# A change to a kernel

A Trainium2 kernel in raw Bass. Each change is traced through the code before it is run; then its result is given, and at the end why.

## The inputs

From the reference program:

~~~python
D_MODEL = 1024
BATCH = 1
SEQ = 1024
DEPTH = 2
DEC_BATCH = 8
DEC_SEQ = 1
PAST_LEN = 4096
PAGE_SIZE = 128
MIX_W = D_MODEL
MLA_V = 128
MLA_W = D_MODEL // 2
MLA_HEADS = MLA_W // MLA_V
MLA_NOPE = 128
MLA_ROPE = 64
MLA_QK = MLA_NOPE + MLA_ROPE
Q_LORA = (3 * D_MODEL) // 8
KV_LORA = D_MODEL // 4
ROPE_THETA = 10000.0
ATTN_SCALE = MLA_QK ** -0.5
Q_BLOCK = 128
RWKV_W = D_MODEL // 4
RWKV_HEAD = 64
RWKV_HEADS = RWKV_W // RWKV_HEAD
DECAY_LORA = 64
ICLR_LORA = 64
SHIFT_W = 3 * RWKV_W + DECAY_LORA + ICLR_LORA
GN_EPS = 64e-5
GM_W = D_MODEL // 4
GM_GROUPS = 4
GM_GROUP_W = GM_W // GM_GROUPS
CHUNK = 128
IN_SPLITS = (Q_LORA, KV_LORA, MLA_ROPE, MLA_W, SHIFT_W, RWKV_W, GM_W, GM_W, GM_W)
IN_W = Q_LORA + KV_LORA + MLA_ROPE + MLA_W + SHIFT_W + RWKV_W + 3 * GM_W
RMS_EPS = 1e-6
kernel_name = "hybrid_mla_rwkv7_gmlp_step"
F32 = jnp.float32
~~~

The reference program's inputs, by name, type and shape:

~~~text
x_prompt: float32 [1, 1024, 1024]
x_sample: float32 [8, 1, 1024]
c_prompt: float32 [1, 1024]
c_sample: float32 [8, 1024]
cache_ckv: float32 [2, 320, 128, 256]
cache_kpe: float32 [2, 320, 128, 64]
page_table: int32 [8, 32]
state_wkv: float32 [2, 8, 4, 64, 64]
state_shift: float32 [2, 8, 896]
w_ada: float32 [2, 1024, 3072]
b_ada: float32 [2, 3072]
norm_pre_g: float32 [2, 1024]
norm_post_g: float32 [2, 1024]
w_in: float32 [2, 1024, 3136]
q_norm_g: float32 [2, 384]
kv_norm_g: float32 [2, 256]
w_uq: float32 [2, 384, 4, 192]
w_uk: float32 [2, 256, 4, 128]
w_uv: float32 [2, 256, 4, 128]
rw_mu: float32 [2, 896]
rw_w0: float32 [2, 256]
rw_w_decay_up: float32 [2, 64, 256]
rw_a0: float32 [2, 256]
rw_w_a_up: float32 [2, 64, 256]
rw_k_k: float32 [2, 256]
rw_k_a: float32 [2, 256]
rw_r_k: float32 [2, 4, 64]
rw_lnx_g: float32 [2, 256]
rw_lnx_b: float32 [2, 256]
gm_ln_g: float32 [2, 256]
gm_ln_b: float32 [2, 256]
gm_w_s: float32 [2, 4, 128, 128]
gm_b_s: float32 [2, 4, 128]
w_out: float32 [2, 1024, 1024]
~~~

## The kernel

This version passes the check below. Parts that the changes do not touch are left out, as marked.

~~~python
import itertools
from contextlib import ExitStack
import numpy as np
import concourse.bass as bass
from concourse import mybir
F32 = mybir.dt.float32
I32 = mybir.dt.int32
ALU = mybir.AluOpType
ACT = mybir.ActivationFunctionType
AX = mybir.AxisListType
P = 128
D = 1024
KT = D // P
S = 1024
NS = 8
T = S + NS
NT = S // P
DEPTH = 2
# ... lines 19 to 21 left out
PAGES, PAGE = 32, 128
# ... lines 23 to 26 left out
CH = T // 3
# ... lines 28 to 39 left out
BLOCKS = ([(f"q{i}", i * 128, 128) for i in range(3)]
# ... lines 41 to 44 left out
          + [(f"gg{i}", 2880 + i * 128, 128) for i in range(2)]
# ... lines 46 to 48 left out
def constants():
# ... lines 50 to 74 left out
    for t in range(9):
        pos = (t * P + i if t < NT else np.full(P, PAGES * PAGE)).astype(np.float32)
        ang = pos[:, None] * inv[None, :]
# ... lines 78 to 81 left out
def bass_hybrid_trunk(nc, a):
    with ExitStack() as ctx:
# ... lines 84 to 94 left out
        PB = ctx.enter_context(nc.psum_tensor("PB", [P, 8, 512], F32))
        R0 = sb("R0", [P, 8 * T])
        R1 = sb("R1", [P, 4096])
        RB = sb("RB", [P, 25792])
        R2, R3 = RB[:, 0:10 * T], RB[:, 10 * T:10 * T + 15416]
        R4 = sb("R4", [P, 7 * (T + 1)])
        WUQ = sb("WUQ", [P, 2304])
        CST = sb("CST", [P, NCONST])
        cT = sb("cT", [P, KT, 9])
        vec = sb("vec", [P, NV_])
        modT = sb("modT", [P, 24, 9])
        sc1 = sb("sc1", [P, KT, 9])
# ... lines 107 to 120 left out
        sm2 = sb("sm2", [P, 176])
# ... lines 122 to 125 left out
        mixT = R0[:].rearrange("p (k t) -> p k t", t=T)
        hT = R2[:, 0:8 * T].rearrange("p (k t) -> p k t", t=T)
        xt = RB[:, 8 * T:8 * T + 9 * D].rearrange("p (t d) -> p t d", d=D)
# ... lines 129 to 161 left out
        ORD = [0, 1, 2, 3, 4, 5, 8, 6, 7]
        rows = lambda t: P if t < NT else NS
        LAST = ORD[8]
        EDGE = ["s_vec", "s_mw0", "s_mw1", "s_mw2", "s_mw3", "s_x", "s_xh", "shift_full", "mw_used", "am_done", "mt_full", "mod_ready",
                "ss_done", "ms_ready", "rx_ready", "xn_ready", "tr_full", "tr_act", "tr_dve", "cp_ready", "s_y0", "s_y1", "s_y2",
                "om_full", "om_done", "mn_full", "mn_done", "cs_done", "vr_full", "ve_done", "sd_done", "gn_done", "o_full", "os_done",
                "om_ready", "or_ready", "ot_done", "y_done", "s_wo0", "s_wo1", "s_wo2", "s_wo3", "s_wo4", "s_gate", "s_or", "s_uv", "clear_done"]
# ... lines 169 to 192 left out
        def shift_weights(sp, m, k, to):
            sp.dma_start(to, a["w_ada"][m:m + 1, :, k, 0:2048].rearrange("o p c -> (o p) c")).then_inc(s_mw[k // 2], 16)
        def first_weights(sp, m):
            sp.dma_start(wkv_in, a["w_kv"][m:m + 1].rearrange("o p (k c) -> (o p) k c", k=KT)).then_inc(s_wkv, 16)
            for i in range(2):
                sp.dma_start(ring[:, i], a["w_in"][m:m + 1, :, i].rearrange("o p k c -> (o p) k c")).then_inc(win_in[i], 16)
            for k in range(KT):
# ... lines 200 to 202 left out
        def shifts(pe, k, w):
            for n in range(4):
                mm = pe.matmul(PB[32 * n:32 * n + 32, 5, :], cP[:, k, :], w[:, n * 512:(n + 1) * 512],
                               start=(k == 0), stop=(k == KT - 1), skip_group_check=True)
            return mm
        def turn_rows(pe, hf, k):
            for j in range(4):
                tr = pe.transpose(PB[:, TB[k % 4], j * P:(j + 1) * P], xt[:, hf * 4 + j, k * P:(k + 1) * P], ident)
            tr.then_inc(tr_full, 1)
        def turn_sample(pe):
            for k in range(KT):
                pe.transpose(PB[:, 4, k * NS:(k + 1) * NS], xt[0:NS, NT, k * P:(k + 1) * P], ident[0:NS, 0:NS])
# ... lines 215 to 235 left out
        def scaled_rows(dve, t):
            n = rows(t)
            dve.tensor_scalar(xt[0:n, t, :], xt[0:n, t, :], rx[0:n, t:t + 1], None, ALU.mult).then_inc(xn_ready, 1)
        first_ada = ada + [R0[:, 4128:6176], R0[:, 6176:8224]]
        with nc.Block() as block:
            @block.sync
            def _(sp):
                sp.dma_start(cT[:], a["cT"]).then_inc(s_c, 16)
                sp.dma_start(xt[:, 0:4, :], a["x_prompt"][0:512].rearrange("(t p) d -> p t d", p=P)).then_inc(s_x, 16)
                sp.dma_start(CST[:], a["consts"]).then_inc(s_xh, 16)
                sp.dma_start(xt[:, 4:8, :], a["x_prompt"][512:1024].rearrange("(t p) d -> p t d", p=P)).then_inc(s_xh, 16)
                sp.dma_start(xt[0:NS, NT, :], a["x_sample"]).then_inc(s_xh, 16)
                for k in range(KT):
# ... lines 249 to 254 left out
            def _(pe):
# ... lines 256 to 263 left out
                for k in range(KT):
# ... lines 265 to 271 left out
                for k in range(KT):
# ... lines 273 to 285 left out
            def _(dve):
# ... lines 287 to 293 left out
                dve.tensor_scalar(ms, ss, 1.0 / D, 1e-6, ALU.mult, ALU.add).then_inc(ms_ready, 1)
# ... lines 295 to 310 left out
            def _(act):
# ... lines 312 to 315 left out
                for t in ORD:
# ... lines 317 to 319 left out
                    sq = act.activation((RB[0:n, t * D:(t + 1) * D] if t < NT else RB[0:n, 17472:17472 + D]), xt[0:n, t, :], ACT.Square, accum_out=ss[0:n, t:t + 1])
                sq.then_inc(ss_done, 1)
                for k in range(KT):
# ... lines 323 to 333 left out
        for layer in range(DEPTH):
            lay = slice(layer, layer + 1)
# ... lines 336 to 398 left out
            def load(sp, q, freed=0):
                regs = [sp.alloc_register(f"page{layer}_{q}_{j}") for j in range(8)]
# ... lines 401 to 422 left out
            last32 = slice(T - 32, T)
# ... lines 424 to 432 left out
            rows = lambda t: P if t < NT else NS
            cols = lambda t: slice(t * P, t * P + rows(t))
            chunk = lambda c: slice(c * CH, (c + 1) * CH)
            pairbank = lambda x, s: PB[:, 3 * s + x, 0:QT]
            def part(b, hf, s):
                n, lo = BLOCKS[b][0], hf * HT + s * QT
# ... lines 439 to 441 left out
                if n[0] == "g":
                    return mixT[:, f, lo:lo + QT]
# ... lines 444 to 446 left out
            JOBS = [("gv", 8), ("gvs", 0)] + [("gv", t) for t in range(8)] \
# ... lines 448 to 452 left out
            NI = NT * H
# ... lines 454 to 459 left out
            X = RB[:, 15464:15464 + 4 * T].rearrange("p (i t) -> p i t", t=T)
# ... lines 461 to 463 left out
            Lr, rL, mxr, nbr = (sm2[:, o:o + 32] for o in (0, 32, 64, 96))
            cmid, cend, e0 = (sm2[:, o:o + 2 * NCH].rearrange("p (f i) -> p f i", f=2) for o in (64, 96, 128))
            decs = sm2[:, 160:176].rearrange("p (f i) -> p f i", f=2)
# ... lines 467 to 479 left out
            halves = [(j, hf) for j in range(len(JOBS)) for hf in range(2) if JOBS[j][0] != "gvs"]
            halves[-3], halves[-2] = halves[-2], halves[-3]
            def feed(n):
                for _ in range(n):
                    j, hf = halves.pop(0)
                    plan.append(("F", j, hf))
                    if hf:
                        plan.append(("E", j, 0))
                    if hf and JOBS[j + 1:] and JOBS[j + 1][0] == "gvs":
# ... lines 489 to 495 left out
            left = len(halves) - 36
# ... lines 497 to 534 left out
            for t in range(NT):
# ... lines 536 to 542 left out
            assert not halves
            with nc.Block() as block:
                @block.sync
                def _(sp):
# ... lines 547 to 557 left out
                    for i in range(4, len(BLOCKS)):
# ... lines 559 to 566 left out
                        if i == 2 * NPAIR - 1:
                            sp.wait_ge(ckv_fin, 9)
                            sp.dma_start(a["ckv"][lay, 0:S].rearrange("o (t p) c -> p (o t) c", p=P), kvraw[:, 0:NT, 0:KVL]).then_inc(s_out, 16)
                            sp.dma_start(a["ckv"][lay, S:T].rearrange("o p c -> (o p) c"), kvraw[0:NS, NT, 0:KVL]).then_inc(s_out, 16)
                            sp.wait_ge(kpe_fin, 1)
                            sp.dma_start(a["kpe"][lay, 0:S].rearrange("o (t p) c -> p (o t) c", p=P), kpeo[:, 0:NT, 0:RP]).then_inc(s_out, 16)
                            sp.dma_start(a["kpe"][lay, S:T].rearrange("o p c -> (o p) c"), kpeo[0:NS, NT, 0:RP]).then_inc(s_out, 16)
# ... lines 574 to 596 left out
                def _(pe):
# ... lines 598 to 608 left out
                    def pair(m):
                        i, j = 2 * m, 2 * m + 1
                        W0, W1 = ring[:, i % 4], ring[:, j % 4]
                        pe.wait_ge(win_in[i % 4], 16 * (i // 4 + 1))
                        for s in range(2):
                            if m:
                                pe.wait_ge(st_act, 4 * m - 1 + s)
                            product(W0[:, 0:4], B11, 0, s, True).then_inc(st_full, 1)
                        pe.wait_ge(sum_done, 2 * m + 2)
                        for s in range(2):
                            if m:
                                pe.wait_ge(st_dve, 10 * m - 3 + s)
                            product(S2, T2, 1, s, True).then_inc(st_full, 1)
                        for s in range(2):
                            pe.wait_ge(st_act, 4 * m + 1 + s)
                            product(W0[:, 4:8], B21, 0, s, False).then_inc(st_full, 1)
                        for s in range(2):
                            pe.wait_ge(st_dve, 10 * m + 1 + s)
                            product(W1[:, 0:4], T3, 1, s, False).then_inc(st_full, 1)
                        if m == 0:
                            pe.wait_ge(gate_done, 1)
                        for s in range(2):
                            if m:
                                pe.wait_ge(st_dve, 10 * m - 1 + s)
                            product(S1, T1, 2, s, True).then_inc(st_full, 1)
                        pe.wait_ge(win_in[j % 4], 16 * (j // 4 + 1))
                        for s in range(2):
                            pe.wait_ge(st_dve, 10 * m + 3 + s)
                            product(W1[:, 4:8], T4, 1, s, False).then_inc(st_full, 1)
                        pe.wait_ge(sum_done, 2 * m + 3)
                        for s in range(2):
                            pe.wait_ge(st_dve, 10 * m + 5 + s)
                            product(S4, B22, 2, s, False).then_inc(st_full, 1)
                    pe.wait_ge(s_wkv, 16)
                    for t in range(9):
                        free_small("kv", t)
                        for k in range(KT):
                            if t < NT:
                                mm = pe.matmul(smlbank("kv", t)[:, 0:KVW], hT[:, k, cols(t)], wkv_in[:, k, :],
                                               start=(k == 0), stop=(k == KT - 1))
# ... lines 649 to 664 left out
                    pe.wait_ge(s_gw, 16 * KT)
                    for k in range(KT):
                        for c in range(4):
                            mm = pe.matmul(PB[32 * c:32 * c + 32, 5, 0:256], cP[:, k, :], gwt[k][:, c * 256:(c + 1) * 256],
                                           start=(k == 0), stop=(k == KT - 1), skip_group_check=True)
# ... lines 670 to 695 left out
                    def q_rotary(t):
                        free_small("qp", t)
                        for k in range(3):
                            mm = pe.matmul(smlbank("qp", t)[0:rows(t), 0:256], qd[:, k, cols(t)], wuq[:, k, 512:768],
# ... lines 700 to 708 left out
                    for m in range(NPAIR):
                        pair(m)
# ... lines 711 to 776 left out
                    for t in range(8):
# ... lines 778 to 780 left out
                        for k in range(2):
                            mm = pe.matmul(smlbank("v", t), ckvT[:, k, cols(t)], wuv[:, k, :], start=(k == 0), stop=(k == 1))
                        mm.then_inc(sm_full, 1)
                    def project(j, hf):
                        n, c = JOBS[j]
                        if hf == 0:
# ... lines 787 to 793 left out
                        for k in range(4 * hf, 4 * hf + 4):
                            if n == "gv":
                                w2 = ring[:, 0:2, k, :]
                                if c < NT:
                                    mm = pe.matmul(jobbank(j)[:, 0:256].rearrange("p (w c) -> p w c", w=2), hT[:, k, cols(c)], w2,
                                                   start=(k == 0), stop=(k == KT - 1))
# ... lines 800 to 807 left out
                            else:
                                mm = pe.matmul(jobbank(j)[:, 0:CH], ring[:, blkno[n] % 4, k, :], hT[:, k, chunk(c)],
                                               start=(k == 0), stop=(k == KT - 1))
                        if hf == 1:
# ... lines 812 to 885 left out
                    def sample_rows():
                        pe.wait_ge(z_done0, NT - 1)
# ... lines 888 to 918 left out
                def _(act):
                    def full(n):
                        act.wait_ge(big_full, bigno[n] + 1)
                    def latent_square(t):
                        act.wait_ge(kv_done, t + 1)
                        return act.activation(R0[:, 6 * T + (t % 8) * KVL:6 * T + (t % 8 + 1) * KVL], kvraw[:, t, 0:KVL], ACT.Square, accum_out=sskv[:, t:t + 1])
# ... lines 925 to 932 left out
                    def after(m):
# ... lines 934 to 937 left out
                        for b in (2 * m, 2 * m + 1):
                            n = BLOCKS[b][0]
                            f = int(n[-1])
                            if n[0] == "q":
                                act.activation(qsq[:, f, :], qd[:, f, :], ACT.Square)
                                act.activation(qd[:, f, :], qd[:, f, :], ACT.Identity, scale=vec[:, V_QN + f:V_QN + f + 1]).then_inc(qg_done, 1)
                            elif n[0] == "g":
                                act.activation(mixT[:, f, :], mixT[:, f, :], ACT.Silu).then_inc(qg_done, 1)
# ... lines 946 to 966 left out
                    def leave(j):
# ... lines 968 to 972 left out
                        if n[:2] == "rw":
                            to, fn = pT[:, f, 1 + c * CH:1 + (c + 1) * CH], ACT.Identity
                        elif n[:2] == "gu":
                            to, fn = uT[:, f, chunk(c)], ACT.Identity
                        elif n[:2] == "gg":
                            to, fn = mixT[:, 6 + f, chunk(c)], ACT.Identity
                        else:
                            to, fn = mixT[:, 4 + f, chunk(c)], ACT.Silu
                        act.activation(to, jobbank(j)[:, 0:CH], fn).then_inc(pj_free[j % 2], 1)
                    def exps(n):
# ... lines 983 to 990 left out
                        act.activation(pbuf(n), sbank(n), ACT.Exp, bias=nbr[:, n:n + 1], scale=scq[:, i:i + 1],
                                       accum_out=Lr[:, n:n + 1]).then_inc(ex_done, 1)
# ... lines 993 to 1001 left out
                    def unit(w, f, c):
# ... lines 1003 to 1009 left out
                        else:
                            to, v = (X, V_W0) if w == "w" else (A2, V_A0)
                            act.activation(to[:, f, chunk(c)], x, ACT.Sigmoid, bias=vec[:, v + f:v + f + 1]).then_inc(rr_done, 1)
# ... lines 1013 to 1022 left out
                    for what, n, x in plan:
# ... lines 1024 to 1035 left out
                        elif what == "sq":
                            act.wait_ge(mx_done, 2 + n)
                            act.activation(A2[:, n, :], q_(2 + n), ACT.Square, scale=vec[:, V_KK + n:V_KK + n + 1]).then_inc(ts_done, 1)
# ... lines 1039 to 1046 left out
                        elif what == "silu":
                            act.activation(mixT[:, 6 + n, :], mixT[:, 6 + n, :], ACT.Silu).then_inc(ea_done, 1)
                @block.gpsimd
                def _(pool):
# ... lines 1051 to 1097 left out
                    for f in range(2):
                        pool.wait_ge(ea_done, f + 5)
                        pool.tensor_tensor(mixT[:, 6 + f, :], mixT[:, 6 + f, :], uT[:, f, :], ALU.mult).then_inc(b_done, 1)
                @block.vector
                def _(dve):
# ... lines 1103 to 1116 left out
                    def pair(m):
                        i, j = 2 * m, 2 * m + 1
                        for s in range(2):
                            dve.wait_ge(st_act, 4 * m + 1 + s)
                            dve.wait_ge(st_full, 14 * m + 3 + s)
                            dve.tensor_tensor(part(i, 1, s), pairbank(1, s), part(j, 0, s), ALU.add).then_inc(st_dve, 1)
                        for s in range(2):
                            dve.wait_ge(st_full, 14 * m + 7 + s)
                            dve.tensor_tensor(part(j, 1, s), pairbank(1, s), part(j, 0, s), ALU.add).then_inc(st_dve, 1)
                        dve.drain()
                        for s in range(2):
                            dve.wait_ge(st_full, 14 * m + 9 + s)
                            dve.tensor_tensor(part(j, 1, s), pairbank(2, s), part(j, 1, s), ALU.add).then_inc(st_dve, 1)
                        if m + 1 < NPAIR:
                            weight_sums(m + 1)
                        for s in range(2):
                            dve.wait_ge(st_full, 14 * m + 11 + s)
                            dve.tensor_tensor(part(j, 0, s), pairbank(1, s), part(j, 0, s), ALU.add).then_inc(st_dve, 1)
                        for s in range(2):
                            dve.wait_ge(st_full, 14 * m + 13 + s)
                            dve.tensor_tensor(part(i, 1, s), pairbank(2, s), part(i, 1, s), ALU.add).then_inc(st_dve, 1)
                        if m + 1 < NPAIR:
                            last_sum(m + 1)
                    dve.memset(kvraw[:, 8, :], 0.0)
                    for t in range(9):
# ... lines 1142 to 1152 left out
                        if t < NT:
# ... lines 1154 to 1159 left out
                    for m in range(NPAIR):
                        pair(m)
                        if m == 0:
                            full("kvs", 0)
                            dve.tensor_copy(kvraw[0:NS, NT, :], smlbank("kvs", 0)[0:NS, 0:KVW]).then_inc(sm_free, 1)
# ... lines 1165 to 1209 left out
                    def turned(t):
                        full("qt", t)
                        to = slice(64 * (t % 2), 64 * (t % 2) + 64)
                        for w in range(2):
                            op = dve.tensor_copy(qpeT[to, :, w, t // 2, :], smlbank("qt", t)[64 * w:64 * w + 64, 0:256].rearrange("p (f c) -> p f c", f=2))
# ... lines 1215 to 1222 left out
                    for t in range(9):
                        full("kt", t)
                        k3 = smlbank("kt", t)[:, 0:384].rearrange("p (j c) -> p j c", j=3)
                        dve.tensor_copy(ckvT[:, :, cols(t)], k3[:, 0:2, 0:rows(t)])
                        if t == 8:
                            dve.tensor_copy(knt[:], k3[:, :, 0:NS])
                        dve.tensor_copy(kpeT[:, cols(t)], k3[:, 2, 0:rows(t)]).then_inc(sm_free, 1)
# ... lines 1230 to 1250 left out
                    def leave(j):
# ... lines 1252 to 1255 left out
                        if (n, t) == ("gv", NT):
# ... lines 1257 to 1259 left out
                        if n == "gvs":
                            t = NT
# ... lines 1262 to 1269 left out
                    def rows_normal(g):
                        dve.wait_ge(pw_done, 3)
                        for t in range(3 * g, 3 * g + 3):
                            last = dve.tensor_scalar(vraw[:, t, :], vraw[:, t, :], mv[:, t, 0:1], rv[:, t:t + 1], ALU.subtract, ALU.mult)
                        if g == 2:
                            last.then_inc(vn_dve, 1)
# ... lines 1276 to 1290 left out
                    def gated(u):
# ... lines 1292 to 1294 left out
                        m = mixT[:, h, i * P:(i + 2) * P]
# ... lines 1296 to 1351 left out
                    def mixing(t):
# ... lines 1353 to 1357 left out
                        dve.tensor_tensor(mixT[:, 6:8, cols(t)], mixT[:, 6:8, cols(t)], zt[:, t % 2], ALU.mult)
                    def sample_rows():
                        dve.wait_ge(z_full0, NT + 1)
# ... lines 1361 to 1364 left out
                        dve.tensor_tensor(mixT[:, 6:8, S:T], mixT[:, 6:8, S:T], zt[:, 0, :, 0:NS], ALU.mult)
# ... lines 1366 to 1466 left out
            gp = sm2[:, 80:152].rearrange("p (k c) -> p k c", c=9)
# ... lines 1468 to 1471 left out
            wo = RB[:, 0:8 * D].rearrange("p (k c) -> p k c", c=D)
# ... lines 1473 to 1477 left out
            mx16, L16, mxm = (sm2[:, o:o + 16] for o in (0, 16, 32))
            Lo2, mxo, fw, gl2, w2 = (sm2[:, o:o + 2] for o in (48, 50, 52, 54, 56))
            m1, nM, gl, rw, nmb = (sm2[:, o:o + 1] for o in (58, 59, 60, 61, 62))
            eo, we = (sm2[0:32, o:o + 1] for o in (64, 65))
            mxa, mxb = sm2[:, 74:75], sm2[:, 75:76]
            gm1, g128 = wsT[0:1, 2, 0:32], wsT[0:1, 1, :]
            sc_ = lambda h: PB[:, 2 * (h % 2):2 * (h % 2) + 2, 0:256]
            hp = (slice(0, 64), slice(64, 128))
# ... lines 1486 to 1493 left out
            DVE_PAIR = (
                "T02 T03 T04 MA T05 T06 H0 LV T07 T08 T09 Y1 T10 MX0 T11 G0 T12 D H1 Y2 T13 T14 T15 G1 T16 Y3 T17 T18 "
# ... lines 1496 to 1524 left out
            with nc.Block() as block:
                @block.sync
                def _(sp):
# ... lines 1528 to 1551 left out
                    sp.dma_start(wo[:, 0], dram("w_out")[:, 0]).then_inc(s_wo[0], 16)
                    sp.wait_ge(kt_used, NB * (NH - 1))
                    sp.dma_start(wo[:, 1], dram("w_out")[:, 1]).then_inc(s_wo[1], 16)
# ... lines 1555 to 1562 left out
                def _(pe):
                    qp = [slice(32 * q, 32 * q + 32) for q in range(4)]
                    heads = [(d, d // 2, d % 2, w) for d in range(4) for w in range(2)]
                    def prepare(p, n):
# ... lines 1567 to 1569 left out
                        at = lambda c, lo=0, w=HC: slice(p * P + c * HC + lo, p * P + c * HC + lo + w)
                        at1 = lambda c: slice(p * P + c * HC + 1, p * P + c * HC + HC + 1)
# ... lines 1572 to 1680 left out
                    for h, what, g in PE_PLAN:
# ... lines 1682 to 1721 left out
                        elif what == "WP":
                            pe.wait_ge(xe_done, NH - 1)
                            pe.wait_ge(s_wo[g], 16)
                            for hf in range(2):
                                pe.matmul(PB[:, hf, :], mixT[:, g, 0:P], wo[:, g, hf * 512:(hf + 1) * 512], start=(g == 0), stop=False)
                        elif what == "GT":
                            pe.wait_ge(st_done, 1)
                            for k in range(KT):
# ... lines 1730 to 1749 left out
                def _(act):
# ... lines 1751 to 1793 left out
                    for h, what, g in ACT_PLAN:
# ... lines 1795 to 1799 left out
                        elif what == "EX":
# ... lines 1801 to 1803 left out
                            act.activation(prb.rearrange("p (s q c) -> p q s c", s=8, q=2), sc_(h).rearrange("p q (s c) -> p q s c", s=8),
                                           ACT.Exp, bias=nmb, scale=SCALE, accum_out=L16[:, h:h + 1]).then_inc(xe_done, 1)
# ... lines 1806 to 1818 left out
                        elif what == "RT":
                            act.activation(sm2[:, 152:153], ones[:, 0:1], ACT.Sqrt)
# ... lines 1821 to 1825 left out
                def _(pool):
# ... lines 1827 to 1830 left out
                    def rowsum(to):
# ... lines 1832 to 1835 left out
                        then_next(pool.tensor_tensor(to.unsqueeze(2), stm[:, :, 0:1], stm[:, :, 1:2], ALU.add))
# ... lines 1837 to 1851 left out
                def _(dve):
# ... lines 1853 to 1869 left out
                    def prepare(p, n):
# ... lines 1871 to 1886 left out
                        elif n == "D":
# ... lines 1888 to 1950 left out
                            dve.tensor_reduce(Lo2, L16.rearrange("p (b f) -> p f b", f=2), AX.X, ALU.add)
                            dve.drain()
                            dve.wait_ge(cb_exp, 1)
                            dve.tensor_tensor(gl2, Lo2, fw, ALU.mult)
                            dve.drain()
                            dve.tensor_reduce(gl, gl2, AX.X, ALU.add)
                            dve.drain()
                            dve.tensor_tensor(gl[0:32], gl[0:32], eo, ALU.add).then_inc(cb_done, 1)
                        elif what == "FC" and g == 5:
                            dve.wait_ge(cb_full, 3)
                            dve.reciprocal(rw, PB[:, 5, 258:259])
                            dve.drain()
                            dve.tensor_scalar(w2, fw, rw, None, ALU.mult)
                            dve.tensor_tensor(we, eo, rw[0:32], ALU.mult)
                            dve.drain()
                            dve.wait_ge(ol_full, 1)
                            dve.wait_ge(s_kn, 16 * NS)
                            dve.tensor_scalar(osb, PB[:, 7, 0:KVL], w2[:, 0:1], None, ALU.mult)
                            dve.drain()
                            dve.scalar_tensor_tensor(osb, PB[:, 7, KVL:2 * KVL], w2[:, 1:2], osb, ALU.mult, ALU.add)
                            dve.drain()
                            dve.scalar_tensor_tensor(osb[0:32], knB, we, osb[0:32], ALU.mult, ALU.add).then_inc(os_ready, 1)
                        elif what == "FC" and g == 6:
                            dve.wait_ge(os_full, 1)
                            dve.tensor_copy(olat[:].rearrange("p r h b -> p r b h"), PB[:, 5, 0:64].rearrange("p (r b h) -> p r b h", r=2, h=H))
            s_y = [sem(f"s_y{i}") for i in range(3)]
            clear_done = sem("clear_done")
            om_full = sem("om_full")
            om_done = sem("om_done")
            mn_full = sem("mn_full")
            mn_done = sem("mn_done")
            cs_done = sem("cs_done")
            vr_full = sem("vr_full")
            ve_done = sem("ve_done")
            sd_done = sem("sd_done")
            gn_done = sem("gn_done")
            o_full = sem("o_full")
            os_done = sem("os_done")
            om_ready = sem("om_ready")
            or_ready = sem("or_ready")
            ot_done = sem("ot_done")
            y_done = sem("y_done")
            gg = R1[:, 1280:2304]
            gs = R1[0:NS, 2304:3328]
            csq = R1[:, 3328:3328 + 2 * CH].rearrange("p (s c) -> p s c", s=2)
            otmp = RB[:, 17472:19520].rearrange("p (s c) -> p s c", s=2)
            sqd = WUQ[:, 0:1024]
            sqx = WUQ[:, 1024:2048]
            sdv = RB[:, 21568:21568 + 2 * CH].rearrange("p (s c) -> p s c", s=2)
# ... lines 2000 to 2005 stand in the diff
            more = layer + 1 < DEPTH
            passing = [x for n, x in made.items() if n not in EDGE and n != "s_c"]
            late_ada = ada + ada[0:2]
            with nc.Block() as block:
                @block.sync
                def _(sp):
                    sp.dma_start(wo[:, 2:4], dram("w_out")[:, 2:4]).then_inc(s_wo[2], 16)
                    sp.dma_start(wo[:, 6:8], dram("w_out")[:, 6:8]).then_inc(s_wo[3], 16)
                    sp.dma_start(wo[:, 4:6], dram("w_out")[:, 4:6]).then_inc(s_wo[4], 16)
                    rows9 = a["scr"].rearrange("v b c -> (v b c)").rearrange("(r c) -> r c", c=D)[2:11]
                    sp.dma_start(gg, rows9[0:1].broadcast_to([P, D])).then_inc(s_gate, 16)
                    sp.dma_start(gs, rows9[1:9]).then_inc(s_gate, 16)
                    old = a["x_stream"][layer] if layer else None
                    sp.dma_start(xt[:, 0:NT, :], (old[0:S] if layer else a["x_prompt"]).rearrange("(t p) d -> p t d", p=P)).then_inc(s_x, 16)
                    sp.dma_start(xt[0:NS, NT, :], old[S:T] if layer else a["x_sample"]).then_inc(s_x, 16)
                    for t in ORD:
                        i = pos[t]
# ... lines 2023 to 2028 stand in the diff
                            for k in range(6):
                                shift_weights(sp, layer + 1, k, late_ada[k])
                            vectors(sp, layer + 1)
                        if more and i == 7:
                            sp.wait_ge(mw_used, 1)
                            for k in range(6, KT):
                                shift_weights(sp, layer + 1, k, late_ada[k])
                    if more:
                        sp.wait_ge(clear_done, 1)
                        sp.wait_ge(shift_full, 1)
# ... lines 2039 to 2045 stand in the diff
                        f, c = GU[u]
                        if u >= 2:
                            pe.wait_ge(mn_done, u - 1)
                        if u >= 4:
                            pe.wait_ge(om_done, 1)
                        pe.matmul(PB[:, 4 + u % 2, 0:CH], half, A3[:, f, c * CH:(c + 1) * CH], start=True, stop=True).then_inc(mn_full, 1)
                    def var(u):
                        if u >= 2:
                            pe.wait_ge(ve_done, u - 1)
                        pe.wait_ge(cs_done, u + 1)
                        pe.matmul(PB[:, 6 + u % 2, 0:CH], half, csq[:, u % 2, :], start=True, stop=True).then_inc(vr_full, 1)
                    def project(t, ks):
                        n = rows(t)
                        if t == 1 and ks[0] == 0:
# ... lines 2060 to 2065 stand in the diff
                            if t == 0:
                                pe.wait_ge(s_wo[wo_part(k)], 16)
                            for hf in range(2):
                                mm = pe.matmul(PB[0:n, 2 * (t % 2) + hf, :], mixT[:, k, cols(t)], wo[:, k, hf * 512:(hf + 1) * 512],
                                               start=(k == 0), stop=(k == 5))
                        if 5 in ks:
                            mm.then_inc(o_full, 1)
                    mean(0)
                    mean(1)
                    var(0)
                    var(1)
                    mean(2)
                    mean(3)
                    pe.wait_ge(s_or, 16)
                    for f in range(2):
                        pe.transpose(PB[:, 3, f * NS:(f + 1) * NS], orow[:, f * P:(f + 1) * P], ident[0:NS, 0:NS])
                    pe.wait_ge(s_uv, 16)
                    for h in range(H):
                        for r in range(2):
                            mm = pe.matmul(PB[:, 2, h * NS:(h + 1) * NS], wuv2[:, r, h * P:(h + 1) * P], olat[:, r, h, :], start=(r == 0), stop=(r == 1))
                    mm.then_inc(om_full, 1)
                    project(0, [2, 3])
                    var(2)
                    var(3)
                    project(0, [6, 7])
                    project(1, [0, 1, 2, 3])
                    project(0, [4, 5])
                    project(1, [6, 7, 4, 5])
                    mean(4)
                    mean(5)
                    project(2, [0, 1, 2, 3, 6, 7])
                    var(4)
# ... lines 2098 to 2104 stand in the diff
                            pe.wait_ge(gn_done, 6)
                            for k in range(KT):
                                for c in range(4):
                                    mm = pe.matmul(PB[32 * c:32 * c + NS, 4, 0:256], mixT[:, k, S:T], wo[:, k, c * 256:(c + 1) * 256],
                                                   start=(k == 0), stop=(k == KT - 1), skip_group_check=True)
                            mm.then_inc(o_full, 1)
                            if more:
                                pe.wait_ge(mn_done, 6)
                                pe.wait_ge(cp_ready, 1)
                                pe.wait_ge(s_mw[0], 32)
                                shifts(pe, 0, late_ada[0])
                                shifts(pe, 1, late_ada[1]).then_inc(mw_used, 1)
                    if more:
                        for k in range(2, KT):
                            if k % 2 == 0:
                                pe.wait_ge(s_mw[k // 2], 32)
# ... lines 2121 to 2126 stand in the diff
                            if k >= 4:
                                pe.wait_ge(tr_act if k % 2 == 0 else tr_dve, (k - 4) // 2 + 1)
                            turn_rows(pe, 0, k)
                            if k == 3:
                                turn_modulation(pe)
                        pe.wait_ge(os_done, pos[NT] + 1)
                        pe.wait_ge(xn_ready, 9)
                        for k in range(KT):
                            pe.wait_ge(tr_act if k % 2 == 0 else tr_dve, k // 2 + 3)
                            turn_rows(pe, 1, k)
                            if k == 3:
                                turn_sample(pe)
                @block.scalar
                def _(act):
                    def square(u):
                        f, c = GU[u]
                        act.wait_ge(mn_done, u + 1)
                        if u >= 2:
                            act.wait_ge(vr_full, u - 1)
                        act.activation(csq[:, u % 2, :], A3[:, f, c * CH:(c + 1) * CH], ACT.Square).then_inc(cs_done, 1)
                    def root(u):
                        act.wait_ge(ve_done, u + 1)
                        act.activation(sdv[:, u % 2, :], sdv[:, u % 2, :], ACT.Sqrt).then_inc(sd_done, 1)
                    def sums(t):
                        n = rows(t)
                        act.wait_ge(o_full, pos[t] + 1)
                        if t == NT:
# ... lines 2154 to 2159 stand in the diff
                        act.wait_ge(y_done, pos[e] + 1)
                        act.activation(sqx[0:rows(e), :], xt[0:rows(e), e, :], ACT.Square, accum_out=ss[0:rows(e), e:e + 1]).then_inc(ss_done, 1)
                    square(0)
                    square(1)
                    for u in (0, 1):
                        root(u)
                    for u in (2, 3):
                        square(u)
                    for u in (2, 3):
                        root(u)
                    for i, t in enumerate(ORD):
                        if i and more:
                            follow(ORD[i - 1])
                        sums(t)
                        if i == 1:
                            for u in (4, 5):
                                square(u)
                            for u in (4, 5):
                                root(u)
                    if more:
                        follow(LAST)
                        act.wait_ge(shift_full, 1)
                        act.activation(am, PB[:, 5, :], ACT.Identity).then_inc(am_done, 1)
                        act.wait_ge(mod_ready, 1)
                        act.drain()
                        for hf in range(2):
                            for k in (0, 2, 4, 6):
                                act.wait_ge(tr_full, 8 * hf + k + 1)
                                act.activation(hT[:, k, 512 * hf:512 * hf + 512], PB[:, TB[k % 4], :], ACT.Identity,
                                               bias=modT[:, k, 0:1], scale=sc1[:, k, 0:1]).then_inc(tr_act, 1)
                @block.gpsimd
                def _(pool):
                    def inverse_root(e):
                        pool.wait_ge(ms_ready, pos[e] + 1)
                        pool.tensor_tensor(rx[0:rows(e), e:e + 1], ms[0:rows(e), e:e + 1], mhalf[0:rows(e), 0:1], ALU.pow).then_inc(rx_ready, 1)
                    if more:
                        pool.dma_reset(span(passing))
                        pool.sem_clear(span(passing)).then_inc(clear_done, 1)
                    for t in ORD:
# ... lines 2199 to 2205 stand in the diff
                @block.vector
                def _(dve):
                    def centre(u):
                        f, c = GU[u]
                        x = A3[:, f, c * CH:(c + 1) * CH]
                        dve.wait_ge(mn_full, u + 1)
                        dve.scalar_tensor_tensor(x, PB[:, 4 + u % 2, 0:CH], -1.0 / 64, x, ALU.mult, ALU.add).then_inc(mn_done, 1)
                    def variance(u):
                        dve.wait_ge(vr_full, u + 1)
                        dve.tensor_scalar(sdv[:, u % 2, :], PB[:, 6 + u % 2, 0:CH], 1.0 / 64, 64e-5, ALU.mult, ALU.add).then_inc(ve_done, 1)
                    def finish(u):
                        f, c = GU[u]
                        cc = slice(c * CH, (c + 1) * CH)
                        x, sd = A3[:, f, cc], sdv[:, u % 2, :]
                        dve.wait_ge(sd_done, u + 1)
                        dve.reciprocal(sd, sd)
                        dve.drain()
                        dve.tensor_tensor(x, x, sd, ALU.mult)
                        dve.drain()
                        dve.tensor_scalar(x, x, vec[:, V_LG + f:V_LG + f + 1], vec[:, V_LB + f:V_LB + f + 1], ALU.mult, ALU.add)
                        dve.drain()
                        dve.tensor_tensor(x, x, q_(f)[:, cc], ALU.add)
                        dve.drain()
# ... lines 2229 to 2245 stand in the diff
                        dve.tensor_copy(cP[:, :, 0:9], cT[:]).then_inc(cp_ready, 1)
                    centre(0)
                    centre(1)
                    variance(0)
                    variance(1)
                    centre(2)
                    centre(3)
                    finish(0)
                    dve.wait_ge(om_full, 1)
                    dve.tensor_copy(A3[:, :, S:T], PB[:, 3, 0:2 * NS].rearrange("p (f c) -> p f c", f=2))
                    dve.tensor_tensor(mixT[:, 0:4, S:T], mixT[:, 0:4, S:T], PB[:, 2, 0:H * NS].rearrange("p (h c) -> p h c", h=H), ALU.mult)
                    dve.drain().then_inc(om_done, 1)
                    finish(1)
                    variance(2)
                    variance(3)
                    finish(2)
                    finish(3)
                    def mean_square(e):
                        m = rows(e)
                        dve.wait_ge(ss_done, pos[e] + 1)
                        dve.tensor_scalar(ms[0:m, e:e + 1], ss[0:m, e:e + 1], 1.0 / D, 1e-6, ALU.mult, ALU.add).then_inc(ms_ready, 1)
                    def normalised(t):
                        dve.wait_ge(rx_ready, pos[t] + 1)
                        dve.wait_ge(s_y[pos[t] % 3], 16 * (pos[t] // 3 + 1))
                        scaled_rows(dve, t)
                    leave(0)
                    for i in range(1, 9):
                        if more:
                            mean_square(ORD[i - 1])
                        leave(ORD[i])
                        if more and i >= 3:
                            normalised(ORD[i - 3])
                        if i == 1:
                            centre(4)
                            centre(5)
                            variance(4)
                            variance(5)
                            finish(4)
                            finish(5)
                    if more:
                        normalised(ORD[6])
                        normalised(ORD[7])
                        mean_square(LAST)
                        normalised(LAST)
                        modulate(dve)
                        for hf in range(2):
                            for k in (1, 3, 5, 7):
                                dve.wait_ge(tr_full, 8 * hf + k + 1)
                                dve.tensor_scalar(hT[:, k, 512 * hf:512 * hf + 512], PB[:, TB[k % 4], :], sc1[:, k, 0:1], modT[:, k, 0:1],
                                                  ALU.mult, ALU.add).then_inc(tr_dve, 1)
                        sample_modulated(dve)
SHAPES = {
    "x_stream": (DEPTH + 1, T, D), "ckv": (DEPTH, T, KVL), "kpe": (DEPTH, T, RP), "wkv_p": (DEPTH, P, 2, 64),
    "wkv_s": (DEPTH, P, 1024), "shift": (DEPTH, P, 7, NS + 1), "vchunk_p": (DEPTH, P, 256), "vchunk_s": (DEPTH, NS, 256),
}
def layout(i):
# ... lines 2302 to 2310 left out
    return {
        "consts": constants(),
        "x_prompt": f("x_prompt")[0], "x_sample": f("x_sample")[:, 0],
        "cT": np.concatenate([f("c_prompt"), f("c_sample")]).reshape(9, KT, P).transpose(2, 1, 0),
# ... lines 2315 to 2331 left out
def results(r):
    x, ckv, kpe = r["x_stream"], r["ckv"], r["kpe"]
# ... lines 2334 to 2351 left out
~~~

## The check

Each version is built for the chip and then run in the instruction-level simulator with its race detector on. The run must end, and the outputs must be finite and agree with the reference within bounds. A version can fail by a data race, a semaphore race, a deadlock, NaN or inf, wrong values, a read of memory that it has not written, or a refusal by the build. The simulator fills memory that was never written with NaN and refuses most reads of bytes that still belong to an earlier tile.

## Change 1, to the kernel above

~~~diff
--- before.py
+++ after.py
@@ -2000,6 +2000,7 @@
             o8 = R1[0:NS, 0:1024]
             pos = {t: i for i, t in enumerate(ORD)}
             oss, oms, ors = sm2[:, 0:9], sm2[:, 9:18], sm2[:, 18:27]
+            osl = sm2[:, 27:28]
             GU = [(f, c) for c in range(3) for f in range(2)]
             pair = lambda t: PB[:, 2 * (t % 2):2 * (t % 2) + 2, :].rearrange("p b c -> p (b c)")
             cols = lambda t: slice(t * P, t * P + rows(t))
@@ -2023,6 +2024,12 @@
                         sp.wait_ge(y_done, i + 1)
                         if i >= 3:
                             sp.wait_ge(s_y[i % 3], 16 * (i // 3))
+                        if t == LAST and not more:
+                            for hf in range(2):
+                                hc = slice(hf * 512, (hf + 1) * 512)
+                                sp.wait_ge(y_done, i + 1 + hf)
+                                sp.dma_start(a["x_stream"][layer + 1, cols(t), hc], xt[:, t, hc]).then_inc(s_y[i % 3], 16)
+                            continue
                         sp.dma_start(a["x_stream"][layer + 1, cols(t)], xt[0:rows(t), t, :]).then_inc(s_y[i % 3], 16)
                         if more and i == 1:
                             sp.wait_ge(gn_done, 6)
@@ -2039,7 +2046,7 @@
                         sp.wait_ge(o_full, 9)
                         first_weights(sp, layer + 1)
                     for i in range(3):
-                        sp.wait_ge(s_y[i], 48)
+                        sp.wait_ge(s_y[i], 48 if more or i < 2 else 64)
                 @block.tensor
                 def _(pe):
                     def mean(u):
@@ -2060,6 +2067,7 @@
                             pe.wait_ge(om_done, 1)
                         if t >= 2 and ks[0] == 0:
                             pe.wait_ge(ot_done, t - 1)
+                            pe.wait_ge(os_done, t - 1)
                         if 4 in ks:
                             pe.wait_ge(gn_done, 2 * ((min((t + 1) * P, T) - 1) // CH) + 2)
                         for k in ks:
@@ -2098,7 +2106,15 @@
                     var(5)
                     project(2, [4, 5])
                     for t in ORD[3:]:
-                        if t < NT:
+                        if t == LAST and not more:
+                            pe.wait_ge(ot_done, t - 1)
+                            pe.wait_ge(os_done, t - 1)
+                            for hf in range(2):
+                                for k in range(KT):
+                                    mm = pe.matmul(PB[:, 2 * (t % 2) + hf, :], mixT[:, k, cols(t)], wo[:, k, hf * 512:(hf + 1) * 512],
+                                                   start=(k == 0), stop=(k == KT - 1))
+                                mm.then_inc(o_full, 1)
+                        elif t < NT:
                             project(t, [0, 1, 2, 3, 6, 7, 4, 5])
                         else:
                             pe.wait_ge(mn_done, 6)
@@ -2121,6 +2137,7 @@
                             mm = shifts(pe, k, late_ada[k])
                         mm.then_inc(shift_full, 1)
                         pe.wait_ge(ot_done, pos[6] + 1)
+                        pe.wait_ge(os_done, pos[6] + 1)
                         pe.wait_ge(ve_done, 6)
                         pe.wait_ge(xn_ready, 4)
                         for k in range(KT):
@@ -2154,6 +2171,12 @@
                             for c in range(4):
                                 act.activation(o8[:, c * 256:(c + 1) * 256], PB[32 * c:32 * c + NS, 4, 0:256], ACT.Identity)
                             act.drain()
+                        if t == LAST and not more:
+                            for hf in range(2):
+                                act.wait_ge(o_full, pos[t] + 1 + hf)
+                                to = oss[:, t:t + 1] if hf == 0 else osl
+                                act.activation(sqd[:, hf * 512:(hf + 1) * 512], PB[:, 2 * (t % 2) + hf, :], ACT.Square, accum_out=to).then_inc(os_done, 1)
+                            return
                         act.activation(sqd[0:n, :], o8 if t == NT else pair(t)[0:n, :], ACT.Square, accum_out=oss[0:n, t:t + 1]).then_inc(os_done, 1)
                         act.drain()
                     def follow(e):
@@ -2199,7 +2222,7 @@
                         n = rows(t)
                         if pos[t] and more:
                             inverse_root(ORD[pos[t] - 1])
-                        pool.wait_ge(om_ready, pos[t] + 1)
+                        pool.wait_ge(om_ready, pos[t] + (2 if t == LAST and not more else 1))
                         pool.tensor_tensor(ors[0:n, t:t + 1], oms[0:n, t:t + 1], mhalf[0:n, 0:1], ALU.pow).then_inc(or_ready, 1)
                     if more:
                         inverse_root(LAST)
@@ -2229,17 +2252,37 @@
                         dve.tensor_tensor(mixT[:, 4 + f, cc], mixT[:, 4 + f, cc], x, ALU.mult).then_inc(gn_done, 1)
                     def leave(t):
                         n = rows(t)
-                        dve.wait_ge(os_done, pos[t] + 1)
-                        dve.tensor_scalar(oms[0:n, t:t + 1], oss[0:n, t:t + 1], 1.0 / D, 1e-6, ALU.mult, ALU.add).then_inc(om_ready, 1)
-                        dve.wait_ge(or_ready, pos[t] + 1)
-                        g = gg if t < NT else gs
+                        e = pos[t]
+                        last = t == LAST and not more
+                        tmp = otmp[0:n, e % 2, :]
                         if t == 0:
                             dve.wait_ge(s_gate, 32)
-                        dve.scalar_tensor_tensor(otmp[0:n, pos[t] % 2, :], o8 if t == NT else pair(t)[0:n, :], ors[0:n, t:t + 1], g, ALU.mult, ALU.mult).then_inc(ot_done, 1)
-                        dve.drain()
+                        if t == NT:
+                            dve.wait_ge(os_done, e + 1)
+                            dve.tensor_tensor(tmp, o8, gs, ALU.mult).then_inc(ot_done, 1)
+                        elif last:
+                            for hf in range(2):
+                                dve.wait_ge(o_full, e + 1 + hf)
+                                dve.tensor_tensor(tmp[:, hf * 512:(hf + 1) * 512], PB[:, 2 * (t % 2) + hf, :], gg[:, hf * 512:(hf + 1) * 512], ALU.mult)
+                        else:
+                            dve.wait_ge(o_full, e + 1)
+                            dve.tensor_tensor(tmp, pair(t), gg, ALU.mult).then_inc(ot_done, 1)
+                        dve.wait_ge(os_done, e + 1)
+                        dve.tensor_scalar(oms[0:n, t:t + 1], oss[0:n, t:t + 1], 1.0 / D, 1e-6, ALU.mult, ALU.add).then_inc(om_ready, 1)
+                        if last:
+                            dve.wait_ge(os_done, e + 2)
+                            dve.drain()
+                            dve.scalar_tensor_tensor(oms[:, t:t + 1], osl, 1.0 / D, oms[:, t:t + 1], ALU.mult, ALU.add).then_inc(om_ready, 1)
+                        dve.wait_ge(or_ready, e + 1)
                         if t == 0:
                             dve.wait_ge(s_x, 32)
-                        dve.tensor_tensor(xt[0:n, t, :], otmp[0:n, pos[t] % 2, :], xt[0:n, t, :], ALU.add).then_inc(y_done, 1)
+                        if last:
+                            for hf in range(2):
+                                hc = slice(hf * 512, (hf + 1) * 512)
+                                dve.scalar_tensor_tensor(xt[:, t, hc], tmp[:, hc], ors[:, t:t + 1], xt[:, t, hc], ALU.mult, ALU.add).then_inc(y_done, 1)
+                        else:
+                            dve.drain()
+                            dve.scalar_tensor_tensor(xt[0:n, t, :], tmp, ors[0:n, t:t + 1], xt[0:n, t, :], ALU.mult, ALU.add).then_inc(y_done, 1)
                     if more:
                         dve.memset(cP, 0.0)
                         dve.drain()
~~~

### Trace

1. The diff, hunk by hunk.
- Hunk 1: new name `osl = sm2[:, 27:28]`.
- Hunk 2 (sync): last tile of the last layer is stored in two halves, on `y_done` and `s_y[i % 3]`.
- Hunk 3 (sync): final wait on `s_y[2]` is 64 in the last layer.
- Hunk 4 (PE `project`): adds `pe.wait_ge(os_done, t - 1)`.
- Hunk 5 (PE): the last tile gets its own matmul loop, banks `2*(t%2)+hf`, one `o_full` increment per half.
- Hunk 6 (PE): adds `pe.wait_ge(os_done, pos[6] + 1)` before `turn_rows`.
- Hunk 7 (ScalarE `sums`): the last tile is squared per bank, into `oss[:, t]` and `osl`, two `os_done` increments.
- Hunk 8 (GpSimd): `om_ready` wait is one higher for the last tile.
- Hunk 9 (VectorE `leave`): the gate product moves to the front and waits on `o_full`; `ors` is applied in the final residual instruction; split forms for the last tile.

2. Constants. `ORD = [0,1,2,3,4,5,8,6,7]`, so `LAST = 7`, `pos[8] = 6`, `pos[6] = 7`, `pos[7] = 8`. `more` is true in layer 0 and false in layer 1. `pair(t)` is banks 0-1 for even t and banks 2-3 for odd t, all 128 partitions.

3. `osl`. `oss`, `oms`, `ors` cover columns 0:27; column 27 is outside them. In the previous block, `L16` (16:32) used it; that block has ended. Who writes it before the read? ScalarE, `accum_out=to` with hf = 1, raising `os_done` to 10. VectorE reads it after `dve.wait_ge(os_done, e + 2)` with e = 8, which is 10. Written first, then read.

4. `s_y` counts. With `more` false, i = 8 uses `s_y[2]`: stores at i = 2, 5 and two at i = 8 give 4 × 16 = 64, matching hunk 3. `s_y[0]` (i = 0, 3, 6) and `s_y[1]` (1, 4, 7) stay at 48. Before i = 8, `sp.wait_ge(s_y[2], 32)` has passed, so only the two halves are in flight, and only their full sum 64 is waited for. No partial count is used.

5. `y_done`. Eight increments for i = 0..7, then 9 and 10 from the halves. Sync waits for 9 before half 0 and 10 before half 1. VectorE's queue is strict FIFO, and the halves touch disjoint columns of `xt[:, 7]`. The first store reads columns 0:512 while the second instruction writes 512:1024; disjoint.

6. `o_full`, `os_done`, `om_ready` in layer 1. Tiles at pos 0..7 give 8 each. The last tile adds 9 and 10 to all three. ScalarE waits `o_full` 9, 10; GpSimd waits `pos[t] + 2 = 10` on `om_ready`; VectorE waits `or_ready` 9. The `dve.drain()` separates the write of `oms[:, 7]` from its read-modify-write. Each count is reachable.

7. PE bank reuse. `ot_done` no longer implies `os_done`, hence hunk 4. For t = 2: `ot_done ≥ 1`, `os_done ≥ 1`, tile 0 finished with banks 0-1 on both engines. For t = 5: 4 covers tile 3. For t = 6: 5 covers pos 0..4, so tile 4. For t = 7: 6 covers tile 5. Hunk 6 waits for 8, which is tile 6. Matmul writes against the readers of the earlier tile are ordered. The new loop has no `gn_done` wait; `pe.wait_ge(gn_done, 6)` in the tile-8 branch comes earlier on the same queue. Each half opens with `start=(k == 0)` in its own bank.

8. Deadlock? `leave(0)` waits `o_full ≥ 1`, which needs `project(0, [4, 5])` with `gn_done ≥ 2`, given by `finish(0)`, `finish(1)` earlier in VectorE's order. `project(2, ...)` waits `os_done ≥ 1` from `sums(0)`, which needs only `o_full ≥ 1` and the roots of u = 2, 3 before it. `sums(1)` follows `follow(0)`, waiting `y_done ≥ 1` from `leave(0)`, which needs `or_ready ≥ 1` after `om_ready ≥ 1`. The chain runs forward; no cycle is found.

9. Values. Old: `(o · ors) · g + x`. New: `(o · g) · ors + x`. Same up to fp32 rounding. Last tile: `oms = oss/D + 1e-6 + osl/D`, the full mean square. Each new VectorE instruction has at most one PSUM tensor input, and the SBUF inputs start at partition 0. `tmp` written by `tensor_tensor` is read after later instructions and a drain in both branches.

10. The moved read of PSUM. Before the change, `leave(t)` began with `dve.wait_ge(os_done, pos[t] + 1)`, so VectorE read `pair(t)` only after ScalarE's Square of it had completed. That wait went with the removed block for this read. Now:
- ScalarE: `act.wait_ge(o_full, pos[t] + 1)`, then `act.activation(sqd[0:n, :], ... pair(t)[0:n, :], ACT.Square, ...)`.
- VectorE: `dve.wait_ge(o_full, e + 1)`, then `dve.tensor_tensor(tmp, pair(t), gg, ALU.mult)`; `dve.wait_ge(os_done, e + 1)` comes only after it.

11. Does another edge order the two reads? Trip t = 0: ScalarE's last wait before `sums(0)` is `ve_done ≥ 4` in `root(3)`, from `variance(3)`, which precedes `leave(0)`. VectorE's last wait on ScalarE is `sd_done ≥ 4` in `finish(3)`, from `root(3)`, which precedes `sums(0)`. Both then wait on `o_full ≥ 1` and both read banks 0 and 1, all four quadrants. Neither read waits for the other. Trip t = 1, layer 0: `mean_square(0)` waits `ss_done ≥ 1` from `follow(0)`, which sits before `sums(1)`; again both reads of banks 2-3 hang on `o_full ≥ 2` alone. Last tile: both read bank 2 on `o_full ≥ 9`, bank 3 on 10. Only t = 8 keeps the `os_done` wait first, and reads SBUF `o8`.

12. Is read against read a fault? The Trainium skill, page "PSUM — Partial Sum Buffer", states that two engines on one bank and quadrant at once raise a collision error, a ScalarE read with a VectorE read included, and that colliding readers mostly get wrong data. The check counts a PSUM bank conflict among data races. The pair is released by the same increment, so the overlap is likely as well as unordered. Whether the race detector flags two reads of a bank is not stated by the Trainium skill; this is the doubt that remains.

13. Remaining place: `otmp` slot reuse. Slot `e % 2` is rewritten two trips after its read, on VectorE only, with a drain of the trip between. `sqd` halves in the last tile are disjoint and follow `act.drain()` of `sums(6)`. Both close.

14. Weighing. Counts, PE bank reuse, `osl` and the arithmetic all close. The one open fault is the unordered ScalarE and VectorE reads of `pair(t)`, present on every schedule and first met in layer 0 at tile 0, banks 0-1. The forecast is a data race in the form of a PSUM bank conflict; a pass is possible only if reads against reads go unflagged.

Verdict before the run: it fails with a data race (chance of passing: 17 in 100).

### Result

The version failed with a data race.

~~~text
PsumBankConflict: PSUM bank conflict (core 0): Activation READ(PB) and the earlier DVE READ(PB) both use PSUM bank 0, partitions 0-31, and nothing orders them: the earlier instruction is DVE instruction #1003 and engine Activation is only synchronized with DVE instructions through #992.
Prior Instruction I-11006 : DVE TensorTensor wait:S[o_full]>=1 out=[dt.float32@RB_set+17472:[[25792, 128], [1, 1024]]] in=[dt.float32@PB_set:[[4096, 128], [1, 1024]], dt.float32@R1_set+1280:[[4096, 128], [1, 1024]]] op=AluOpType.mult  update:S[ot_done]++1
Current Instruction I-10820 : ACT Activation wait:S[o_full]>=1 out=[dt.float32@WUQ_set:[[2304, 128], [1, 1024]], dt.float32@sm2_set:[[176, 128], [1, 1]]] in=[dt.float32@PB_set:[[4096, 128], [1, 1024]], 0, 1, 0] func=ActivationFunctionType.Square  update:S[os_done]++1
~~~

## Trying a fix

Steps 10 to 12 found it: DVE #1003, the `tensor_tensor` on `pair(t)`, and ScalarE's Square both wait only for `o_full` >= 1 and read PSUM bank 0, while Activation knows DVE only through #992. Both product waits, the last tile's included, must count `os_done`.

~~~diff
--- before.py
+++ after.py
@@ -2263,8 +2263,8 @@
                         elif last:
                             for hf in range(2):
-                                dve.wait_ge(o_full, e + 1 + hf)
+                                dve.wait_ge(os_done, e + 1 + hf)
                                 dve.tensor_tensor(tmp[:, hf * 512:(hf + 1) * 512], PB[:, 2 * (t % 2) + hf, :], gg[:, hf * 512:(hf + 1) * 512], ALU.mult)
                         else:
-                            dve.wait_ge(o_full, e + 1)
+                            dve.wait_ge(os_done, e + 1)
                             dve.tensor_tensor(tmp, pair(t), gg, ALU.mult).then_inc(ot_done, 1)
                         dve.wait_ge(os_done, e + 1)
~~~

Each Square now precedes VectorE's product on its banks, and implies `o_full` too; the product still stands ahead of the wait for `or_ready`. In the last tile, counts 9 and 10 release banks 2 and 3 separately. ScalarE needs no product of the same tile to raise `os_done`, so no cycle appears. What remains is a fault in the split last tile or its stores that the first stop hid; its counts close. Chance of passing: 88 in 100.

The patched version passed the check.

The pass confirms the cause and shows no second fault; the patched version was not run on a chip. The patch cures the fault. It gives up the overlap of each product with the Square of the same banks, but keeps the product ahead of the wait for `or_ready`. The `os_done` waits added in `project` and before `turn_rows` are now implied by `ot_done`; no run tested them alone.

## Why change 1 failed

The rule is in the Trainium skill, "PSUM — Partial Sum Buffer": two engines may not use one bank and quadrant at once, read against read included. In the original kernel `dve.wait_ge(os_done, pos[t] + 1)` stood before VectorE's read and protected it. A run on a chip would go wrong whenever the reads overlap: the page reports status 1004 and mostly wrong data for colliding readers (not run).

The trace in hindsight. Steps 10 to 12 decided it and hold. The message settles the doubt of step 12: the simulator flags two unordered reads of a bank. It does not name the layer, so "layer 0" in step 14 is likely, not shown. Step 3's "that block has ended" rested on an ordering between blocks that is not printed, and the counts of steps 4 and 6 assumed semaphores starting at 0 in each layer, which left-out lines decide; the pass of the patched version agrees with both. The trace named no second fault, and the run of the patched version showed none.

To carry over. When a change moves one engine's access to PSUM ahead of its wait on another engine, check whether that engine reads or writes the same bank and quadrant, at any address. A shared wait on the matmul's semaphore orders both readers after the write but not against each other.
